# A change to a kernel

A Trainium2 kernel in Tile for eight cores. Each change is traced through the code before it is run; then its result is given, and at the end why.

## The inputs

From the reference program:

~~~python
D_MODEL = 1024
BATCH = 1
SEQ = 256
DEPTH = 1
GRID_W = 64
CTX_LEN = 256
HGRN_HEADS = 4
HGRN_DK = 128
HGRN_DV = 128
HGRN_W = HGRN_HEADS * HGRN_DK
GLA_HEADS = 4
GLA_DK = 64
GLA_DV = 128
GLA_WK = GLA_HEADS * GLA_DK
GLA_WV = GLA_HEADS * GLA_DV
GLA_GATE_RANK = 16
GLA_GATE_NORMALIZER = 16.0
CHUNK = 64
IN_SIZES = (HGRN_W, HGRN_W, HGRN_W, HGRN_W, HGRN_W,
            GLA_WK, GLA_WK, GLA_WV, GLA_GATE_RANK, GLA_GATE_RANK, GLA_WV,
            D_MODEL, D_MODEL)
IN_DIM = sum(IN_SIZES)
N_EXPERTS = 32
TOP_K = 4
D_EXPERT = 1024
SWIGLU_LIMIT = 7.0
SWIGLU_ALPHA = 1.702
MOE_BLOCK = 256
NORM_EPS = 1e-6
kernel_name = "hybrid_hgrn2_gla_moe_prefix_dit"
_drawn_inputs = setup_float32
def setup_float32(seed: int = 0) -> dict:
    key = jax.random.key(0)
    ks = jax.random.split(key, 27)
    nrm = lambda k, shape, s: jax.random.normal(k, shape, jnp.float32) * s
    gain = lambda k, shape: 1.0 + 0.02 * jax.random.normal(k, shape, jnp.float32)
    D, E, F = D_MODEL, N_EXPERTS, D_EXPERT
    return {
        "x": nrm(ks[0], (BATCH, SEQ, D), 1.0),
        "c": nrm(ks[1], (BATCH, D), 1.0),
        "ctx": nrm(ks[2], (BATCH, CTX_LEN, D), 1.0),
        "c_ctx": nrm(ks[3], (D,), 1.0),
        "w_ada": nrm(ks[4], (DEPTH, D, 6 * D), 0.5 * D ** -0.5),
        "b_ada": nrm(ks[5], (DEPTH, 6 * D), 0.01),
        "g_pre_mix": gain(ks[6], (DEPTH, D)),
        "g_post_mix": gain(ks[7], (DEPTH, D)),
        "g_pre_ffn": gain(ks[8], (DEPTH, D)),
        "g_post_ffn": gain(ks[9], (DEPTH, D)),
        "w_in": nrm(ks[10], (DEPTH, D, IN_DIM), D ** -0.5),
        "hgrn_lb": nrm(ks[11], (DEPTH + 1, 2, HGRN_W), 0.1),
        "hgrn_norm_w": gain(ks[12], (DEPTH, HGRN_DV)),
        "gla_gk_w2": nrm(ks[13], (DEPTH, 2, GLA_GATE_RANK, GLA_WK), GLA_GATE_RANK ** -0.5),
        "gla_gk_b": nrm(ks[14], (DEPTH, 2, GLA_WK), 0.1),
        "gla_norm_w": gain(ks[15], (DEPTH, GLA_DV)),
        "w_up_a": nrm(ks[16], (DEPTH, HGRN_W, D), HGRN_W ** -0.5),
        "w_up_b": nrm(ks[17], (DEPTH, GLA_WV, D), GLA_WV ** -0.5),
        "w_o": nrm(ks[18], (DEPTH, D, D), D ** -0.5),
        "w_router": nrm(ks[19], (DEPTH, D, E), D ** -0.5),
        "b_router": nrm(ks[20], (DEPTH, E), 0.01),
        "w_gate": nrm(ks[21], (DEPTH, E, D, F), D ** -0.5),
        "b_gate": nrm(ks[22], (DEPTH, E, F), 0.01),
        "w_up": nrm(ks[23], (DEPTH, E, D, F), D ** -0.5),
        "b_up": nrm(ks[24], (DEPTH, E, F), 0.01),
        "w_down": nrm(ks[25], (DEPTH, E, F, D), F ** -0.5),
        "b_down": nrm(ks[26], (DEPTH, E, D), 0.01),
    }
def setup_float32(seed=0):
    import zlib
    import numpy as np
    out = dict(_drawn_inputs(seed))
    spreads = {}
    factors = {'g_post_mix': 4.354,
     'g_post_ffn': 8.0,
     'hgrn_norm_w': 7.767,
     'gla_norm_w': 4.674,
     'b_router': 2.9,
     'b_gate': 8.0,
     'b_up': 8.0,
     'b_down': 8.0}
    for name, (base, spread) in spreads.items():
        noise = np.random.default_rng([zlib.crc32(name.encode()), seed]).standard_normal(out[name].shape)
        drawn = base * np.exp(spread * noise) if base else spread * noise
        out[name] = __import__('jax').numpy.asarray(drawn.astype(out[name].dtype))
    for name, factor in factors.items():
        out[name] = (out[name] * factor).astype(out[name].dtype)
    return out
def setup_inputs():
    return {k: jnp.asarray(v).astype(jnp.bfloat16) for k, v in setup_float32(0).items()}
~~~

## The kernel

This version passes the check below.

~~~python
import numpy as np
import concourse.bass as bass
import concourse.tile as tile
from concourse import mybir
F32 = mybir.dt.float32
F16 = mybir.dt.float16
BF = mybir.dt.bfloat16
U16 = mybir.dt.uint16
I32 = mybir.dt.int32
AF = mybir.ActivationFunctionType
OP = mybir.AluOpType
AX = mybir.AxisListType
P = 128
EPS = 1e-6
CAP = 128
GROUPS = [list(range(8))]
def input_shard_spec():
    k = ("core_a", "core_b", "hbm")
    e = (None, k, None, None)
    b = (None, k, None)
    return {
        "w_gate": e, "w_up": e, "w_down": e, "b_gate": b, "b_up": b, "b_down": b,
        "w_up_a": (None, None, k), "w_up_b": (None, None, k), "w_o": b,
    }
def _consts():
    p = np.arange(P)[:, None]
    q = np.arange(P)[None, :]
    f32 = [np.eye(P)]
    f32.append(((p // 64 == q // 64) & (p % 16 == q % 16)) * 1.0)
    f32 += [np.where(p < 64, 1.0, -1.0), np.where(p < 64, -1.0, 1.0), np.where(p < 64, 0.0, -1.0), np.where(p < 64, 1.0, 0.0)]
    f16 = [np.eye(P), (p < q) * 1.0, np.broadcast_to(q - 1000.0, (P, P))]
    for ql in range(2):
        f16.append((np.arange(32)[None, :] == ql * 16 + p % 16) * 1.0)
    f16.append(np.concatenate([np.repeat(np.eye(4), P, axis=1), np.zeros((P - 4, 4 * P))]))
    same = p // 64 == q // 64
    msk = [same & (p <= q)] * 4 + [same & (p >= q)] * 4
    cat = lambda l, d: np.ascontiguousarray(np.concatenate(l, axis=1).astype(d))
    return cat(f32, np.float32), cat(f16, np.float16), cat([m * 1 for m in msk], np.uint16)
class Arena:
    def __init__(self, pool, base, end):
        self.pool, self.at, self.end = pool, base, end
    def __call__(self, name, shape, dt, at=None):
        n = int(np.prod(shape[1:])) * SZ[dt]
        n = (n + 31) // 32 * 32
        if at is None:
            at = self.at
            self.at += n
        assert at + n <= self.end, (name, at, n, self.end)
        return self.pool.tile(shape, dt, name=name, tag=name, offset=at)
SZ = {F32: 4, F16: 2, BF: 2, U16: 2, I32: 4}
def kernel(tc, ins, outs):
    nc = tc.nc
    V, A, T, G, S = nc.vector, nc.scalar, nc.tensor, nc.gpsimd, nc.sync
    out = outs[0]
    t32, t16, tmk = _consts()
    ctab, ctab16, ctabm = nc.inline_tensor(t32, name="ctab"), nc.inline_tensor(t16, name="ctab16"), nc.inline_tensor(tmk, name="ctabm")
    SYNC = mybir.DependencyInfo(mybir.DependencyClass.Sync, mybir.DependencyReason.DATA)
    with tc.sbuf_pool(name="sb", bufs=1) as sb, tc.psum_pool(name="ps", bufs=1) as pp, tc.manual_schedule():
        SLOT = 16384
        NS = 10
        XB = NS * SLOT + 11 * 1024 + 512
        hi = Arena(sb, NS * SLOT, XB)
        xa = Arena(sb, XB, 212800)
        lo = Arena(sb, 5 * SLOT, 8 * SLOT)
        lo2 = Arena(sb, 8 * SLOT, NS * SLOT)
        pcount = [0]
        def ps(shape, dt, bank, name=None):
            pcount[0] += 1
            nm = name or f"ps{pcount[0]}"
            return pp.tile(shape, dt, name=nm, tag=nm, offset=bank * 2048)
        def after(ins_, dep):
            tc.add_manual_dep(ins_.ins, dep.ins.name, SYNC, reason="order")
        cc, blocks = [None], []
        def open_(outs_, n):
            blocks.append(tc.collective(replica_groups=GROUPS, shared_outs=[o[:] for o in outs_], sems=n))
            cc[0] = blocks[-1].__enter__()
        def close():
            blocks.pop().__exit__(None, None, None)
        ctb = hi("ctb", [P, 260], F32)
        idf, blk = ctb[:, 0:128], ctb[:, 128:256]
        s_, ns_, nb_, fm_ = (ctb[:, 256 + k : 257 + k] for k in range(4))
        cth = hi("cth", [P, 960], F16)
        idh, tri, iot = cth[:, 0:128], cth[:, 128:256], cth[:, 256:384]
        selR = [cth[:, 384 + 32 * k : 416 + 32 * k] for k in range(2)]
        sel4 = cth[0:4, 448:960].rearrange("p (e n) -> p e n", e=4)
        ones = hi("ones", [P, P], F32)
        oneh = hi("oneh", [P, P], F16)
        idb = hi("idb", [P, P], BF)
        epst = hi("epst", [P, 1], F32)
        vc = lo("vc", [16, P], BF)
        v1 = lo("v1", [56, P], BF)
        v2 = lo("v2", [P, P], BF)
        xt = lo("xt", [P, 4, 1024], BF)
        wada1 = lo("wada1", [P, 8, 256], BF)
        SCR = lo.at
        scr = lo("scr", [P, 1024], BF)
        scr2 = lo("scr2", [P, 1024], BF)
        dg = lo("dg", [P, 2, 4, P], F16)
        ma1 = hi("ma1", [P, 8, 4], F32)
        open_([ma1], 1)
        A.preload_act_table_set("natural_log_exp_and_others")
        pids = S.partition_id()
        pidg = G.partition_id()
        A.dma_start(out=vc[0:8, :], in_=ins["c"][0].rearrange("(k p) -> k p", p=P))
        A.dma_start(out=vc[8:16, :], in_=ins["c_ctx"].rearrange("(k p) -> k p", p=P))
        A.dma_start(out=ctb[:], in_=ctab[:, :])
        wav = ins["w_ada"][0].rearrange("(k p) f -> p k f", p=P)
        S.dma_start(out=wada1[:], in_=wav[:, :, bass.ds(pids * 256, 256)])
        A.dma_start(out=xt[:, 0:2, :], in_=ins["ctx"][0].rearrange("(t p) d -> p t d", p=P))
        S.dma_start(out=v1[8:56, :], in_=ins["b_ada"][0].rearrange("(k p) -> k p", p=P))
        S.dma_start(out=v1[0:8, :], in_=ins["g_pre_mix"][0].rearrange("(k p) -> k p", p=P))
        A.dma_start(out=xt[:, 2:4, :], in_=ins["x"][0].rearrange("(t p) d -> p t d", p=P))
        V.memset(epst[:], EPS)
        V.memset(v2[:], 0.0)
        wiv = ins["w_in"][0].rearrange("(k p) f -> p k f", p=P)
        def pair(dst, lo_, width, reg, n):
            return [S.dma_start(out=dst(d), in_=wiv[:, :, bass.ds(reg + (lo_ + d * width), n)]) for d in range(2)]
        wz = lo("wz", [P, 8, 2, 64], BF)
        wr = lo("wr", [P, 8, 32], BF)
        w2 = lo("w2", [32, P], BF)
        wg = lo("wg", [P, 8, 2, P], BF)
        wq = lo("wq", [P, 8, P], BF)
        wv = lo("wv", [P, 8, 2, 128], BF)
        wog = lo("wog", [P, 8, P], BF)
        wmg = lo("wmg", [P, 8, 2, 128], BF)
        wada2 = lo("wada2", [P, 8, 512], BF)
        G.memset(w2[:], 0.0)
        G.memset(wg[:], 0.0)
        V.memset(ones[:], 1.0)
        V.memset(oneh[:], 1.0)
        G.dma_start(out=w2[0:16, 0:32], in_=ins["gla_gk_w2"][0, 0][:, bass.ds(pidg * 32, 32)])
        G.dma_start(out=w2[16:32, 64:96], in_=ins["gla_gk_w2"][0, 1][:, bass.ds(pidg * 32, 32)])
        G.dma_start(out=v2[32:34, :].rearrange("l (d c) -> l d c", d=2), in_=ins["hgrn_lb"][:, :, bass.ds(pidg * 64, 64)])
        G.dma_start(
            out=v2[34:35, :].rearrange("l (d c) -> l d c", d=2)[:, :, 0:32],
            in_=ins["gla_gk_b"][0:1, :, bass.ds(pidg * 32, 32)],
        )
        HF = lo2.at
        hf = lo2("hf", [P, 8, 256], F32)
        hT = lo2("hT", [P, 8, 512], F16)
        hL = lo2("hL", [P, 8, 256], F16)
        V.tensor_copy(idb[:], idf)
        pc_ = ps([P, 16], BF, 0)
        T.transpose(pc_[:], vc[:], idb[0:16, 0:16])
        ce = hi("ce", [P, 16], F32)
        cf = hi("cf", [P, 16], F32)
        cT = hi("cT", [P, 2, 2, 8], F16)
        A.activation(ce[:], pc_[:], AF.Exp, scale=-1.0)
        V.tensor_scalar(ce[:], ce[:], 1.0, None, OP.add)
        V.reciprocal(ce[:], ce[:])
        V.tensor_tensor(cf[:], pc_[:], ce[:], OP.mult)
        V.tensor_copy(cT[:, 0].rearrange("p a k -> p (a k)"), cf[:])
        V.tensor_tensor(cT[:, 1].rearrange("p a k -> p (a k)"), cf[:], cT[:, 0].rearrange("p a k -> p (a k)"), OP.subtract)
        pm1 = ps([P, 2, 2, 2], F32, 1)
        for j in range(2):
            for k in range(8):
                T.matmul(pm1[:, j].rearrange("p h a -> p (h a)"), lhsT=wada1[:, k, j * 128 : (j + 1) * 128], rhs=cT[:, :, :, k].rearrange("p h a -> p (h a)"), start=k == 0, stop=k == 7)
        md1 = hi("md1", [P, 2, 2], F32)
        V.tensor_copy(md1[:], pm1[:, :, 0])
        V.tensor_tensor(md1[:], md1[:], pm1[:, :, 1], OP.add)
        def send(i, dst, src, **kw):
            return cc[0].remote_dma_broadcast_einops(kw.pop("view", dst), src, remote_sem=cc[0].sems[i], **kw)
        def recv(i, dst, inc):
            cc[0].wait_inc(cc[0].sems[i], inc, acquire=[dst])
        inc = send(0, ma1[:], md1[:].rearrange("p a b -> p (a b)"), repeat="R p f -> S p R f")
        trig1 = cc[0].last_trigger
        recv(0, ma1[:], inc)
        close()
        hp = pids // 2
        sp_ = pids % 2
        hpg = pidg // 2
        v1b = lo("v1b", [26, P], BF)
        mk = xa("mk", [P, 2, 4, P], U16)
        late = [S.dma_start(out=wr[:], in_=wiv[:, :, 3584:3616])]
        late += pair(lambda d: wz[:, :, d, :], 512, 512, pids * 64, 64)
        late += pair(lambda d: wv[:, :, d, :], 1536, 1536, hp * 128, 128)
        late += pair(lambda d: wg[:, :, d, 0:32], 2560, 256, pids * 32, 32)
        late += [S.dma_start(out=wq[:, :, 0:64], in_=wiv[:, :, bass.ds(pids * 64, 64)])]
        late += [S.dma_start(out=wada2[:], in_=wav[:, :, bass.ds(pids * 512 + 2048, 512)])]
        late += [S.dma_start(out=wog[:], in_=wiv[:, :, bass.ds(hp * 128 + sp_ * (3616 - 2048) + 2048, 128)])]
        late += pair(lambda d: wmg[:, :, d, :], 4128, 1024, pids * 128, 128)
        for d in late[:3]:
            after(d, trig1)
        G.dma_start(out=cth[:], in_=ctab16[:, :])
        G.dma_start(out=mk[:], in_=ctabm[:, :].rearrange("p (d c i) -> p d c i", d=2, c=4))
        for r, nm in ((0, "g_post_mix"), (8, "g_pre_ffn"), (16, "g_post_ffn")):
            G.dma_start(out=v1b[r : r + 8, :], in_=ins[nm][0].rearrange("(k p) -> k p", p=P))
        G.dma_start(out=v1b[24:25, :], in_=ins["hgrn_norm_w"][:, :])
        G.dma_start(out=v1b[25:26, :], in_=ins["gla_norm_w"][:, :])
        slots = []
        loads = []
        def load(e, m, at, paced=True):
            w = sb.tile([P, 8, 1024], BF, name=f"ew{len(slots)}", tag=f"ew{len(slots)}", offset=at)
            src = ins[("w_gate", "w_up", "w_down")[m]][0, e].rearrange("(k p) f -> p k f", p=P)
            for q in range(8):
                d = S.dma_start(out=w[:, q : q + 1, :], in_=src[:, q : q + 1, :])
                if paced:
                    after(d, loads[-4] if len(loads) >= 4 else late[8 + len(loads)])
                    loads.append(d)
            slots.append(w)
            return w
        xw = Arena(sb, 212800 - 7168, 212800)
        wup = xw("wup", [P, 8, 128], BF)
        wo = xw("wo", [P, 1024], BF)
        S.dma_start(out=wup[:, 0:4, :], in_=ins["w_up_a"][0].rearrange("(k p) f -> p k f", p=P))
        S.dma_start(out=wup[:, 4:8, :], in_=ins["w_up_b"][0].rearrange("(k p) f -> p k f", p=P))
        S.dma_start(out=wo[:], in_=ins["w_o"][0])
        xs = xw("xs", [P, 256], BF)
        for b in range(2):
            for q in range(4):
                S.dma_start(out=xs[b * 64 + q * 16 : b * 64 + q * 16 + 16, :], in_=ins["x"][0, bass.ds(pids * 16 + 128 * b, 16), q * 256 : q * 256 + 256])
        wrt = xw("wrt", [P, 8, 32], BF)
        S.dma_start(out=wrt[:], in_=ins["w_router"][0].rearrange("(k p) e -> p k e", p=P))
        brt = xw("brt", [32, 32], BF)
        S.dma_start(out=brt[:], in_=ins["b_router"][0:1, :].broadcast_to([32, 32]))
        ws = [load(i // 3, i % 3, i * SLOT) for i in range(5)]
        wrf = xw("wrf", [P, 8, 32], F32)
        ssq = hi("ssq", [P, 4], F32)
        rst = hi("rst", [P, 4], F32)
        for t in range(4):
            if t % 2 == 0:
                A.activation(scr[:], xt[:, t, :], AF.Square, accum_out=ssq[:, t : t + 1])
            else:
                V.scalar_tensor_tensor(scr2[:], xt[:, t, :], 1.0, xt[:, t, :], OP.mult, OP.mult, accum_out=ssq[:, t : t + 1])
        A.activation(rst[:], ssq[:], AF.Ln, scale=1.0 / 1024, bias=epst[:])
        A.activation(rst[:], rst[:], AF.Exp, scale=-0.5)
        for t in range(4):
            V.tensor_scalar(dg[:, 0, t, :], idf, rst[:, t : t + 1], None, OP.mult)
        for t in range(4):
            V.scalar_tensor_tensor(dg[:, 1, t, :], idf, rst[:, t : t + 1], dg[:, 0, t, :], OP.mult, OP.subtract)
        pv1 = ps([P, 56], BF, 2)
        T.transpose(pv1[:], v1[:], idb[0:56, 0:56])
        vec1 = hi("vec1", [P, 56], F32)
        V.tensor_copy(vec1[:], pv1[:])
        bada = vec1[:, 8:56]
        pv2 = ps([P, P], BF, 3)
        T.transpose(pv2[:], v2[:], idb[:])
        vec2 = hi("vec2", [P, 3], F32)
        V.tensor_copy(vec2[:], pv2[:, 32:35])
        ab = hi("ab", [P, 2, 2, 8], F32)
        t1 = hi("t1", [P, 2, 8], F32)
        mav = ma1[:].rearrange("p r (j w) -> p w (r j)", j=2)
        V.tensor_tensor(ab[:, 1], mav[:, :, 0:8], bada[:, 0:8].unsqueeze(1).broadcast_to([P, 2, 8]), OP.add)
        V.tensor_tensor(t1[:], mav[:, :, 8:16], bada[:, 8:16].unsqueeze(1).broadcast_to([P, 2, 8]), OP.add)
        V.scalar_tensor_tensor(ab[:, 0], t1[:], 1.0, vec1[:, 0:8].unsqueeze(1).broadcast_to([P, 2, 8]), OP.add, OP.mult)
        G.tensor_copy(wg[:, :, :, 64:96], wg[:, :, :, 0:32])
        G.tensor_copy(wq[:, :, 64:128], wq[:, :, 0:64])
        for k in range(8):
            pt = ps([P, 512], F32, (k + 4) % 8)
            for t in (2, 3, 0, 1):
                for l_ in range(2):
                    T.matmul(pt[:, t * 128 : (t + 1) * 128], lhsT=xt[:, t, k * 128 : (k + 1) * 128], rhs=dg[:, l_, t, :], start=l_ == 0, stop=l_ == 1)
            A.activation(hf[:, k, :], pt[:, 256:512], AF.Identity, scale=ab[:, 0, 0, k : k + 1], bias=ab[:, 1, 0, k : k + 1])
            V.tensor_scalar(hT[:, k, 0:256], pt[:, 0:256], ab[:, 0, 1, k : k + 1], ab[:, 1, 1, k : k + 1], OP.mult, OP.add)
            V.tensor_copy(hT[:, k, 256:512], hf[:, k, :])
        for k in range(0, 8, 2):
            G.tensor_tensor(hL[:, k : k + 2, :], hf[:, k : k + 2, :], hT[:, k : k + 2, 256:512], OP.subtract)
        ma2 = hi("ma2", [P, 8, 4], F32)
        gsn = lo2("gsn", [P, 8, 2, 16], F32)
        grc = lo2("grc", [P, 8, 32], F32)
        orc = lo2("orc", [P, 8, 64], F32)
        open_([ma2, grc, orc], 3)
        lb = hi("lb", [P, 4], F32)
        V.tensor_tensor(lb[:, 0:1], vec2[:, 1:2], vec2[:, 0:1], OP.subtract)
        A.activation(lb[:, 0:1], lb[:, 0:1], AF.Exp)
        V.tensor_scalar(lb[:, 0:1], lb[:, 0:1], 1.0, None, OP.add)
        V.reciprocal(lb[:, 1:2], lb[:, 0:1])
        V.tensor_scalar(lb[:, 2:3], lb[:, 1:2], -1.0, 1.0, OP.mult, OP.add)
        V.tensor_scalar(lb[:, 3:4], lb[:, 1:2], 1.0, None, OP.subtract)
        lb0, oml, nom = lb[:, 1:2], lb[:, 2:3], lb[:, 3:4]
        gkb = vec2[:, 2:3]
        ngkb = hi("ngkb", [P, 1], F32)
        V.tensor_scalar(ngkb[:], gkb, -1.0, None, OP.mult)
        def proj(psl, w, movs):
            n = 8 * len(movs)
            for i in range(n):
                T.matmul(psl, lhsT=w(i % 8), rhs=movs[i // 8](i % 8), start=i == 0, stop=i == n - 1)
        allt = lambda k: hT[:, k, :]
        xtok = lambda k: hT[:, k, 256:512]
        xlow = lambda k: hL[:, k, :]
        vsb = xa("vsb", [P, 4, 256], F16)
        def proj_v(half):
            pv = ps([P, 2, 256], F32, 5 + half)
            for t2 in range(2):
                t = half * 2 + t2
                n = 16 if half else 8
                for i in range(n):
                    st = hL[:, i % 8, t2 * 128 : (t2 + 1) * 128] if i >= 8 else hT[:, i, t * 128 : (t + 1) * 128]
                    T.matmul(pv[:, t2, :], lhsT=st, rhs=wv[:, i % 8].rearrange("p d c -> p (d c)"), start=i == 0, stop=i == n - 1)
            return pv
        pr = ps([32, 512], F32, 1)
        pz = ps([P, 512], F32, 0)
        for k in range(8):
            T.matmul(pr[:], lhsT=wr[:, k, :], rhs=allt(k), start=k == 0, stop=k == 7)
            T.matmul(pz[:], lhsT=wz[:, k].rearrange("p d c -> p (d c)"), rhs=allt(k), start=k == 0, stop=k == 7)
        rT = lo("rT", [32, 512], F16, at=SCR)
        A.copy(rT[:], pr[:])
        pgk = ps([P, 512], F32, 2)
        proj(pgk[:], lambda k: wg[:, k, 1, :], [allt])
        pgg = ps([P, 512], F32, 3)
        T.matmul(pgg[:], lhsT=w2[:], rhs=rT[:], start=True, stop=True)
        pq = ps([P, 2, 256], F32, 4)
        proj(pq[:, 0, :], lambda k: wq[:, k, :], [xtok, xlow])
        proj(pq[:, 1, :], lambda k: wg[:, k, 0, :], [xtok, xlow])
        pv0 = proj_v(0)
        pv1_ = proj_v(1)
        ws.append(load(1, 2, 5 * SLOT))
        pm2 = ps([P, 4, 2], F32, 7)
        for j in range(4):
            for k in range(8):
                T.matmul(pm2[:, j], lhsT=wada2[:, k, j * 128 : (j + 1) * 128], rhs=cT[:, :, 0, k], start=k == 0, stop=k == 7)
        G_ = xa("G_", [P, 2, 512], F32)
        CU = xa("CU", [P, 2, 512], F32)
        KEY = xa("KEY", [P, 2, 512], F32)
        QT = xa("QT", [P, 2, 256], F32)
        EA = xa.at
        ea, eb, la, tn = (xa(n, [P, 512], F32) for n in ("ea", "eb", "la", "tn"))
        one512 = xa("one512", [P, 512], BF)
        V.memset(one512[:], 1.0)
        AA = G_
        A.activation(ea[:], pz[:], AF.Exp, scale=-1.0)
        A.activation(eb[:], pgg[:], AF.Exp, scale=-1.0, bias=ngkb[:])
        V.tensor_scalar(ea[:], ea[:], 1e30, None, OP.min)
        V.tensor_scalar(eb[:], eb[:], 1e30, None, OP.min)
        A.activation(la[:], ea[:], AF.Ln, bias=1.0)
        A.activation(ea[:], ea[:], AF.Ln, scale=lb0, bias=1.0)
        A.activation(eb[:], eb[:], AF.Ln, bias=1.0)
        V.tensor_scalar(tn[:], pgg[:], gkb, 1.0 / 16, OP.add, OP.mult)
        V.tensor_tensor(G_[:, 0, :], ea[:], la[:], OP.subtract)
        A.activation(la[:], la[:], AF.Exp, scale=-1.0)
        G.tensor_scalar(KEY[:, 0, :], la[:], nom, oml, OP.mult, OP.add)
        V.tensor_tensor_scan(CU[:, 0, :], one512[:], G_[:, 0, :], 0.0, OP.mult, OP.add)
        V.scalar_tensor_tensor(AA[:, 0], G_[:, 0], nb_, CU[:, 0], OP.mult, OP.add)
        V.scalar_tensor_tensor(G_[:, 1, :], eb[:], -1.0 / 16, tn[:], OP.mult, OP.min)
        V.tensor_tensor_scan(CU[:, 1, :], one512[:], G_[:, 1, :], 0.0, OP.mult, OP.add)
        V.scalar_tensor_tensor(AA[:, 1], G_[:, 1], nb_, CU[:, 1], OP.mult, OP.add)
        A.copy(KEY[:, 1, :], pgk[:])
        A.copy(QT[:, 0, :], pq[:, 0, :])
        A.mul(QT[:, 1, :], pq[:, 1, :], 0.125)
        W4D = [P, 2, 4, 64]
        v4 = lambda ap: ap.rearrange("p u (c t) -> p u c t", c=4)
        bc = lambda r: r[:].unsqueeze(3).broadcast_to(W4D)
        midc = hi("midc", [P, 2, 4], F32)
        RM = xa.at
        rm = xa("rm", [P, 2, 256], F32)
        V.tensor_copy(midc[:], AA[:, :, 256 + 32 : 512 : 64])
        V.tensor_tensor(v4(rm[:]), v4(AA[:, :, 256:512]), bc(midc), OP.subtract)
        V.tensor_scalar(rm[:], rm[:], 80.0, -80.0, OP.min, OP.max)
        BD = hi("BD", [P, 2, 5], F32)
        G.tensor_copy(BD[:], CU[:, :, 255:512:64])
        RS = hi("RS", [P, 2, 4], F32)
        RE = hi("RE", [P, 2, 4], F32)
        bE = hi("bE", [P, 2], F32)
        G.tensor_scalar(bE[:], BD[:, :, 0], fm_, None, OP.mult)
        for dst, l_ in ((RE, 1), (RS, 0)):
            G.tensor_copy(dst[0:64], BD[0:64, :, l_ : l_ + 4])
            G.tensor_copy(dst[64:128], BD[64:128, :, 1 - l_ : 5 - l_])
        XS = hi("XS", [P, 2, 4], F32)
        XE = hi("XE", [P, 2, 4], F32)
        DC = hi("DC", [P, 2, 4], F32)
        G.tensor_tensor(XE[:], midc[:], RE[:], OP.subtract)
        G.tensor_tensor(XS[:], midc[:], RS[:], OP.subtract)
        G.tensor_tensor(DC[:], BD[:, :, 1:5], BD[:, :, 0:4], OP.subtract)
        hq = Arena(sb, HF, HF + 8192)
        kdc = hq("kdc", [P, 2, 256], F32)
        kct = hq("kct", [P, 2, 256], F16)
        qA = hq("qA", [P, 2, 256], F32)
        kA = hq("kA", [P, 2, 256], F32)
        qS = hq("qS", [P, 2, 256], F16)
        kE = lo2("kE", [P, 2, 256], F16)
        for u in range(2):
            A.activation(kdc[:, u, :], AA[:, u, 0:256], AF.Exp, scale=ns_, bias=bE[:, u : u + 1])
        A.activation(kA[:], rm[:], AF.Exp, scale=ns_)
        A.activation(XE[:], XE[:], AF.Exp, scale=ns_)
        A.activation(qA[:], rm[:], AF.Exp, scale=s_)
        A.activation(XS[:], XS[:], AF.Exp, scale=s_)
        A.activation(DC[:], DC[:], AF.Exp)
        A.copy(vsb[:, 0:2, :], pv0[:])
        A.copy(vsb[:, 2:4, :], pv1_[:])
        V.tensor_tensor(kA[:], kA[:], KEY[:, :, 256:512], OP.mult)
        V.tensor_tensor(v4(kE[:]), v4(kA[:]), bc(XE), OP.mult)
        V.tensor_tensor(qA[:], qA[:], QT[:], OP.mult)
        G.tensor_tensor(kct[:], kdc[:], KEY[:, :, 0:256], OP.mult)
        G.tensor_tensor(v4(qS[:]), v4(qA[:]), bc(XS), OP.mult)
        md2 = hi("md2", [P, 4], F32)
        V.tensor_copy(md2[:], pm2[:, :, 0])
        V.tensor_tensor(md2[:], md2[:], pm2[:, :, 1], OP.add)
        pkt = [ps([P, 4, P], F16, 2), ps([P, 4, P], F16, 7)]
        kT = lo2("kT", [P, 8, P], F16)
        sm = lo2("sm", [P, 2, 4, P], F16)
        G.memset(sm[:], 0.0)
        inc = send(0, ma2[:], md2[:], repeat="R p f -> S p R f")
        recv(0, ma2[:], inc)
        G.tensor_copy(wrf[:], wrt[:])
        pss = [ps([P, 2, 2, P], F32, d) for d in range(2)]
        def turn(i, src):
            for u in range(2):
                for t in range(2):
                    T.transpose(pkt[i][:, u * 2 + t, :], src[:, u, t * 128 : (t + 1) * 128], idh)
            A.copy(kT[:, 4 - 4 * i : 8 - 4 * i], pkt[i][:])
        turn(1, kct)
        turn(0, kE)
        pkv = [ps([P, 2, 2, P], F32, 4 + par) for par in range(2)]
        for u in range(2):
            for t in range(2):
                for par in range(2):
                    r = slice(par * 64, par * 64 + 64)
                    T.matmul(pkv[par][:, u, t, :], lhsT=kT[r, 4 + u * 2 + t, :], rhs=vsb[r, 2 + t, u * 128 : (u + 1) * 128], start=True, stop=True)
        psc = ps([P, 2, P], F32, 3)
        for u in range(2):
            for t in range(2):
                T.matmul(psc[:, u, :], lhsT=kT[:, u * 2 + t, :], rhs=vsb[:, t, u * 128 : (u + 1) * 128], start=t == 0, stop=t == 1)
        for d in range(2):
            for u in range(2):
                for t in range(2):
                    r = slice(d * 64, d * 64 + 64)
                    cs = slice(t * 128, t * 128 + 128)
                    T.matmul(pss[d][:, u, t, :], lhsT=kA[r, u, cs], rhs=qA[r, u, cs], start=True, stop=True)
        pg1 = ps([P, 256], F32, 2, name="pg1")
        proj(pg1[:], lambda k: wog[:, k, :], [xtok, xlow])
        ST = lo2("ST", [P, 2, 4, P], F16)
        V.tensor_copy(ST[0:64, :, 0, :], psc[0:64])
        V.tensor_copy(ST[64:128, :, 3, :], psc[64:128])
        for step in range(3):
            for u in range(2):
                c = step
                V.scalar_tensor_tensor(
                    ST[0:64, u, c + 1, :], ST[0:64, u, c, :], DC[0:64, u, c : c + 1], pkv[c % 2][0:64, u, c // 2, :], OP.mult, OP.add
                )
                c = 3 - step
                V.scalar_tensor_tensor(
                    ST[64:128, u, c - 1, :], ST[64:128, u, c, :], DC[64:128, u, c : c + 1], pkv[c % 2][64:128, u, c // 2, :], OP.mult, OP.add
                )
            if step < 2:
                V.copy_predicated(sm[:, step], mk[:, step], pss[step][:].rearrange("p u t i -> p (u t) i"))
        po = ps([P, 2, 256], F32, 6)
        osn = xa("osn", [P, 8, 2, 2, 16], F32, at=RM)
        gv4 = lambda ap: ap.rearrange("p (b s t) -> p s b t", b=2, s=8)
        for u in range(2):
            for t in range(2):
                o_ = po[:, u, t * 128 : (t + 1) * 128]
                vv_ = vsb[:, 2 + t, u * 128 : (u + 1) * 128]
                T.matmul(o_, lhsT=vv_, rhs=sm[:, 0, u * 2 + t, :], start=True, stop=False)
                T.matmul(o_, lhsT=vv_, rhs=sm[:, 1, u * 2 + t, :], start=False, stop=True)
                for c2 in range(2):
                    c = t * 2 + c2
                    T.matmul(
                        po[:, u, c * 64 : c * 64 + 64], lhsT=ST[:, u, c, :], rhs=qS[:, u, c * 64 : c * 64 + 64], start=False, stop=True,
                        skip_group_check=True,
                    )
        ge = xa("ge", [P, 3, 256], F32, at=EA)
        def sig(dst, src):
            A.activation(dst, src, AF.Exp, scale=-1.0)
            A.activation(dst, dst, AF.Ln, bias=1.0)
            A.activation(dst, dst, AF.Exp, scale=-1.0)
        sig(ge[:, 2, :], pg1[:])
        V.tensor_tensor(gsn[:], gv4(ge[:, 2, :]), gv4(pg1[:]), OP.mult)
        inc1 = send(1, grc[:], gsn[:].rearrange("p s b t -> p s (b t)"), rearrange="R p S f -> S p R f")
        V.tensor_copy(osn[:, :, 0], gv4(po[:, 0, :]))
        A.copy(osn[:, :, 1], gv4(po[:, 1, :]))
        inc = send(2, orc[:], osn[:].rearrange("p s u b t -> p s (u b t)"), rearrange="R p S f -> S p R f")
        recv(1, grc[:], inc1)
        recv(2, orc[:], inc)
        close()
        pg0 = ps([P, 2, 256], F32, 0)
        for d in range(2):
            proj(pg0[:, d, :], lambda k: wmg[:, k, d, :], [xtok])
        sig(ge[:, 0:2, :], pg0[:])
        sgT = ge[:, 0:2, :]
        xm = Arena(sb, XB + 4096, 212800)
        b4 = xm("b4", [P, 3, 1024], BF)
        selb = xm("selb", [P, 4, P], BF)
        V.memset(b4[:], 0.0)
        for i, nm in enumerate(("b_gate", "b_up", "b_down")):
            A.dma_start(out=b4[0:4, i, :], in_=ins[nm][0])
        G.tensor_copy(selb[:].rearrange("p e n -> p (e n)"), cth[:, 448:960])
        pv3 = ps([P, 26], BF, 3)
        T.transpose(pv3[:], v1b[:], idb[0:26, 0:26])
        vec3 = hi("vec3", [P, 26], F32)
        V.tensor_copy(vec3[:], pv3[:])
        ws.append(load(2, 0, 6 * SLOT))
        ws.append(load(2, 1, 7 * SLOT))
        mo = hi("mo", [P, 32], F32)
        V.tensor_tensor(mo[:], ma2[:].rearrange("p r f -> p (r f)"), bada[:, 16:48], OP.add)
        vv = hi("vv", [P, 4, 2, 4], F32)
        qh = lambda ap: ap.rearrange("p (q h) -> p h q", h=2)
        V.tensor_tensor(vv[:, 0], qh(mo[:, 0:8]), qh(vec3[:, 0:8]), OP.mult)
        V.scalar_tensor_tensor(vv[:, 1], qh(mo[:, 16:24]), 1.0, qh(vec3[:, 8:16]), OP.add, OP.mult)
        V.tensor_copy(vv[:, 2], qh(mo[:, 8:16]))
        V.tensor_tensor(vv[:, 3], qh(mo[:, 24:32]), qh(vec3[:, 16:24]), OP.mult)
        vlh = xa("vlh", [P, 8, 2, 4, 16], F32, at=EA + 4096)
        for b in range(2):
            V.tensor_copy(vlh[:, :, b], vv[:].rearrange("p v h q -> p (v h) q").unsqueeze(3).broadcast_to([P, 8, 4, 16]))
        vbc = hi("vbc", [P, 4, 256], F32)
        gt1g, sc2g, sh2, gt2g = (vbc[:, i, :] for i in range(4))
        mx = Arena(sb, HF, HF + 20 * 1024)
        mx2 = Arena(sb, HF + 24 * 1024, HF + 31 * 1024)
        roA = mx("roA", [P, 8, 256], F16)
        mrc = mx("mrc", [P, 2, 1024], F16)
        open_([roA, mrc], 2)
        ov = orc[:].rearrange("p (h s) (u t) -> p h s u t", s=2, u=2)
        om = mx("om", [P, 2, 4, 32], F32)
        for u in range(2):
            V.tensor_tensor(om[:, u], ov[:, :, 0, u, :], ov[:, :, 1, u, :], OP.add)
        osq = mx("osq", [P, 256], F32)
        omf = om[:].rearrange("p u h t -> p (u h t)")
        A.activation(osq[:], omf, AF.Square)
        pss_ = ps([P, 256], F32, 0)
        T.matmul(pss_[:], lhsT=ones[:], rhs=osq[:], start=True, stop=True)
        rr = mx("rr", [P, 256], F32)
        A.activation(rr[:], pss_[:], AF.Ln, scale=1.0 / 128, bias=epst[:])
        A.activation(rr[:], rr[:], AF.Exp, scale=-0.5)
        gv = grc[:].rearrange("p (h u) t -> p u h t", u=2)
        for u in range(2):
            V.scalar_tensor_tensor(om[:, u], om[:, u], vec3[:, 24 + u : 25 + u], gv[:, u], OP.mult, OP.mult)
        ro = mx("ro", [P, 256], F16)
        V.tensor_tensor(ro[:], omf, rr[:], OP.mult)
        recv(0, roA[:], send(0, roA[:], ro[:], repeat="R p f -> S p R f"))
        py = ps([P, 2, 256], F32, 1)
        for u in range(2):
            for h in range(4):
                i = u * 4 + h
                T.matmul(
                    py[:, u, :].rearrange("p (b r t) -> p r b t", b=2, r=8), lhsT=wup[:, i, :],
                    rhs=roA[:, :, i * 32 : i * 32 + 32].rearrange("p r (b t) -> p r b t", b=2), start=h == 0, stop=h == 3,
                )
        pvv = [ps([P, 4, 128], F32, 2), ps([P, 4, 128], F32, 3)]
        for i in range(8):
            T.matmul(pvv[i // 4][:, i % 4, :], lhsT=vlh[:, i].rearrange("p b q t -> p (b q t)"), rhs=idf, start=True, stop=True)
        yg = mx("yg", [P, 2, 256], F32)
        V.tensor_tensor(yg[:], sgT, py[:], OP.mult)
        zT = mx("zT", [P, 256], F16)
        V.tensor_tensor(zT[:], yg[:, 0], yg[:, 1], OP.add)
        msn = mx("msn", [P, 2, 1024], F16)
        for b in range(2):
            for h in range(2):
                pm = ps([P, 512], F32, 4 + b * 2 + h)
                T.matmul(pm[:], lhsT=zT[:, b * 128 : (b + 1) * 128], rhs=wo[:, h * 512 : (h + 1) * 512], start=True, stop=True)
                (V.tensor_copy if h else A.copy)(msn[:, b, h * 512 : (h + 1) * 512], pm[:])
        def reduce8(dst_bank, i, src, dst):
            recv(i, dst[:], send(i, dst[:], src[:], rearrange="R (S t) b f -> S (R t) b f"))
            pr_ = ps([P, 256], F32, dst_bank)
            for j in range(4):
                b, qh = j // 2, j % 2
                for ql in range(2):
                    q = qh * 2 + ql
                    T.matmul(pr_[32 * j : 32 * j + 32, :], lhsT=selR[ql], rhs=dst[:, b, q * 256 : q * 256 + 256], start=ql == 0, stop=ql == 1)
            return pr_
        def rstd(src, name, bank, arena):
            sq = arena(name + "q", [P, 256], F32)
            ss = arena(name + "s", [P, 1], F32)
            A.activation(sq[:], src, AF.Square, accum_out=ss[:])
            p_ = ps([P, 1], F32, bank)
            T.matmul(p_[:], lhsT=blk, rhs=ss[:], start=True, stop=True)
            r_ = arena(name + "r", [P, 1], F32)
            A.activation(r_[:], p_[:], AF.Ln, scale=1.0 / 1024, bias=epst[:])
            A.activation(r_[:], r_[:], AF.Exp, scale=-0.5)
            return r_[:]
        for i in range(2):
            A.copy(vbc[:, 2 * i : 2 * i + 2, :].rearrange("p v f -> p (v f)"), pvv[i][:].rearrange("p a f -> p (a f)"))
        pmr = reduce8(6, 1, msn, mrc)
        close()
        htok = xm("htok", [P, 2, 1024], F16, at=XB)
        Wm = xm("Wm", [P, 2, 4], F32)
        open_([htok, Wm], 2)
        r1 = rstd(pmr[:], "r1", 7, mx2)
        mg = mx2("mg", [P, 256], F32)
        V.tensor_tensor(mg[:], pmr[:], gt1g, OP.mult)
        x1 = hi("x1", [P, 256], F32)
        V.scalar_tensor_tensor(x1[:], mg[:], r1, xs[:], OP.mult, OP.add)
        r2 = rstd(x1[:], "r2", 0, mx2)
        V.tensor_tensor(mg[:], x1[:], sc2g, OP.mult)
        h2 = mx2("h2", [P, 256], F32)
        V.scalar_tensor_tensor(h2[:], mg[:], r2, sh2, OP.mult, OP.add)
        h2h = mx2("h2h", [P, 256], F16)
        A.copy(h2h[:], h2[:])
        inch = send(
            0, htok[:], h2h[:].rearrange_multi_partition("(c t) f -> c t f", t=16), view=htok[:].rearrange("p b (q f) -> p (b q) f", q=4),
            repeat="R c t f -> S (R t) c f",
        )
        pht = ps([P, 2, P], F32, 1)
        for c in range(2):
            T.transpose(pht[:, c, :], h2[:, c * 128 : (c + 1) * 128], idf)
        hTr = mx2("hTr", [P, 2, 4, 2, 16], F32)
        for c in range(2):
            (V.tensor_copy if c else A.copy)(hTr[:, c].rearrange("p q b t -> p b q t"), pht[:, c].rearrange("p (b q t) -> p b q t", b=2, q=4))
        plg = ps([32, 32], F32, 2)
        for k in range(8):
            q, c = k // 2, k % 2
            T.matmul(
                plg[:], lhsT=hTr[:, c, q].rearrange("p b t -> p (b t)"), rhs=wrf[:, k, :], start=k == 0, stop=k == 7
            )
        lg = mx2("lg", [32, 32], F32)
        V.tensor_tensor(lg[:], plg[:], brt[:], OP.add)
        m8 = mx2("m8", [32, 8], F32)
        V.max(m8[:], lg[:])
        nm = mx2("nm", [32, 1], F32)
        V.tensor_scalar(nm[:], m8[:, 0:1], -1.0, None, OP.mult)
        ex = mx2("ex", [32, 32], F32)
        A.activation(ex[:], lg[:], AF.Exp, bias=nm[:])
        wts = mx2("wts", [32, 32], F32)
        sm_ = mx2("sm_", [32, 1], F32)
        V.scalar_tensor_tensor(wts[:], lg[:], m8[:, 3:4], ex[:], OP.is_ge, OP.mult, accum_out=sm_[:])
        V.reciprocal(sm_[:], sm_[:])
        V.tensor_scalar(wts[:], wts[:], sm_[:], None, OP.mult)
        incw = send(1, Wm[:], wts[:].rearrange_multi_partition("(b t) e -> b t e", b=2), rearrange="R b t (S e) -> S (R t) b e")
        pA = [ps([P, 4, CAP], F32, 4 + i, name=f"pA{i}") for i in range(2)]
        pgu = [ps([P, 2, 2, CAP], F32, 6 + i, name=f"pgu{i}") for i in range(2)]
        for p_ in pgu:
            V.memset(p_[:], 0.0)
        recv(0, htok[:], inch)
        recv(1, Wm[:], incw)
        close()
        ws += [load(i // 3, i % 3, (i % NS) * SLOT) for i in range(8, 12)]
        Wh = xm("Wh", [P, 2, 4], F16)
        M = xm("M", [P, 2, 4], F16)
        V.tensor_scalar(M[:], Wm[:], 0.0, None, OP.is_gt)
        ppos = ps([P, 3, 4], F32, 3)
        T.matmul(ppos[:, 2, :], lhsT=oneh[:], rhs=M[:, 0, :], start=True, stop=False)
        T.matmul(ppos[:, 2, :], lhsT=oneh[:], rhs=M[:, 1, :], start=False, stop=True)
        T.matmul(ppos[:, 0, :], lhsT=tri, rhs=M[:, 0, :], start=True, stop=True)
        T.matmul(ppos[:, 1, :], lhsT=tri, rhs=M[:, 1, :], start=True, stop=False)
        T.matmul(ppos[:, 1, :], lhsT=oneh[:], rhs=M[:, 0, :], start=False, stop=True)
        cnt = xm("cnt", [1, 8], I32)
        cmx = xm("cmx", [1, 1], F32)
        pos = xm("pos", [P, 2, 4], F32)
        Sx = xm("Sx", [P, 4, 2, CAP], BF)
        V.tensor_scalar(cnt[:, 0:4], ppos[0:1, 2, :], 1.0, float(CAP), OP.max, OP.min)
        V.scalar_tensor_tensor(pos[:], M[:], -1000.0, ppos[:, 0:2, :], OP.mult, OP.add)
        def places(e):
            for b in range(2):
                V.tensor_scalar(Sx[:, e, b, :], iot, pos[:, b, e : e + 1], None, OP.is_equal)
        places(0)
        V.tensor_reduce(cmx[:], ppos[0:1, 2, :], AX.X, OP.max)
        V.tensor_copy(cnt[:, 4:5], cmx[:])
        V.tensor_copy(Wh[:], Wm[:])
        for e in range(1, 4):
            places(e)
        regs = {}
        def count(e):
            n_e = T.value_load(cnt[0:1, e : e + 1], min_val=1, max_val=CAP)
            regs[e] = T.shape_register(e)
            T.move_shape([regs[e]], [[(1, n_e)]])
        SGMAX = float(1.0 / (1.0 + np.exp(-1.702 * 7.0)))
        xg = [xm(f"xg{i}", [P, 8, CAP], BF) for i in range(4)]
        Px = xm("Px", [P, 4, 2, P], BF)
        act = [xm(f"act{i}", [P, 8, CAP], BF) for i in range(2)]
        yT = xm("yT", [P, 8, CAP], F16)
        yw = [xm("yw0", [P, 1024], F16)]
        wn = xm("wn", [P, 4], F32)
        tmp = [[xm(f"{v}{i}", [P, 2, CAP], F16) for v in ("gm", "uc", "sg", "tt")] for i in range(2)]
        flat = lambda p_: p_[:].rearrange("p a n -> p (a n)")
        def gather(e, pg):
            for h in range(2):
                for k in range(4):
                    for b in range(2):
                        d0 = (h * 4 + k) * 128
                        T.matmul(pg[h][:, k, :], lhsT=htok[:, b, d0 : d0 + 128], rhs=Sx[:, e, b, :], start=b == 0, stop=b == 1)
                (V.tensor_copy if h else A.copy)(xg[e][:, h * 4 : h * 4 + 4, :], pg[h][:])
        def weights(es, pw):
            for e in es:
                for b in range(2):
                    T.matmul(pw[:, e : e + 1], lhsT=Sx[:, e, b, :], rhs=Wh[:, b, e : e + 1], start=b == 0, stop=b == 1)
            V.tensor_copy(wn[:, es[0] : es[-1] + 1], pw[:, es[0] : es[-1] + 1])
        def lists(es, pt_):
            for e in es:
                for b in range(2):
                    T.matmul(pt_[:, (e - es[0]) * 2 + b, :], lhsT=Sx[:, e, b, :], rhs=idh, start=True, stop=True)
            A.copy(Px[:, es[0] : es[-1] + 1].rearrange("p e b n -> p (e b) n"), pt_[:, 0 : 2 * len(es)])
        def gate_up(e, fp, sh):
            pg = pgu[fp % 2]
            wj = ws[e * 3 : e * 3 + 2]
            for f2 in range(2):
                fs = slice((fp * 2 + f2) * 128, (fp * 2 + f2 + 1) * 128)
                for j in range(2):
                    T.matmul(sh(pg[:, j, f2, :]), lhsT=b4[:, j, fs], rhs=sh(selb[:, e, :]), start=True, stop=False)
                    for k in range(8):
                        T.matmul(sh(pg[:, j, f2, :]), lhsT=wj[j][:, k, fs], rhs=sh(xg[e][:, k, :]), start=False, stop=k == 7)
            gm, uc, sg, tt = tmp[fp % 2]
            A.activation(sg[:], pg[:, 0], AF.Sigmoid, scale=1.702)
            V.tensor_scalar(gm[:], pg[:, 0], 7.0, None, OP.min)
            V.tensor_scalar(uc[:], pg[:, 1], 7.0, -7.0, OP.min, OP.max)
            V.scalar_tensor_tensor(tt[:], uc[:], 1.0, gm[:], OP.add, OP.mult)
            V.scalar_tensor_tensor(act[e % 2][:, fp * 2 : fp * 2 + 2, :], sg[:], SGMAX, tt[:], OP.min, OP.mult)
        def evac_y(e):
            y = yw[e % 2]
            A.activation(y[:, 0:512], flat(pA[0]), AF.Copy, scale=wn[:, e : e + 1])
            V.tensor_scalar(y[:, 512:1024], flat(pA[1]), wn[:, e : e + 1], None, OP.mult)
        def down_T(e, sh):
            wd = ws[e * 3 + 2]
            for d in range(8):
                o_ = sh(pA[d // 4][:, d % 4, :])
                T.matmul(o_, lhsT=b4[:, 2, d * 128 : d * 128 + 128], rhs=sh(selb[:, e, :]), start=True, stop=False)
                for f in range(8):
                    T.matmul(o_, lhsT=wd[:, f, d * 128 : d * 128 + 128], rhs=sh(act[e % 2][:, f, :]), start=False, stop=f == 7)
            A.copy(yT[:, 0:4, :], pA[0][:])
            V.tensor_copy(yT[:, 4:8, :], pA[1][:])
        def turn_y(e):
            for d in range(8):
                T.matmul(pA[d // 4][:, d % 4, :], lhsT=yT[:, d, :], rhs=idh, start=True, stop=True)
            evac_y(e)
        def down(e):
            wd = ws[e * 3 + 2]
            for h in range(2):
                T.matmul(flat(pA[h]), lhsT=sel4[:, e, :], rhs=b4[0:4, 2, h * 512 : (h + 1) * 512], start=True, stop=False)
            for f in range(8):
                for h in range(2):
                    T.matmul(flat(pA[h]), lhsT=act[e % 2][:, f, :], rhs=wd[:, f, h * 512 : (h + 1) * 512], start=False, stop=f == 7)
            evac_y(e)
        pac = []
        def combine(e, first):
            for h in range(2):
                for b in range(2):
                    T.matmul(
                        pac[b * 2 + h][:], lhsT=Px[:, e, b, :], rhs=yw[e % 2][:, h * 512 : (h + 1) * 512], start=first, stop=True,
                        skip_group_check=True,
                    )
        dyn = lambda e: (lambda ap: ap.shape_from_register(regs[e]))
        pG = [ps([P, 4, CAP], F32, i, name=f"pG{i}") for i in range(2)]
        gather(0, pG)
        gather(1, pA)
        count(0)
        gate_up(0, 0, dyn(0))
        gather(2, pG)
        gate_up(0, 1, dyn(0))
        gather(3, pA)
        count(1)
        gate_up(0, 2, dyn(0))
        weights(range(4), ps([P, 4], F32, 3)[:])
        lists([0, 1], ps([P, 4, P], F32, 2)[:])
        gate_up(0, 3, dyn(0))
        lists([2, 3], ps([P, 4, P], F32, 1)[:])
        count(2)
        gate_up(1, 0, dyn(1))
        gate_up(1, 1, dyn(1))
        down_T(0, dyn(0))
        count(3)
        over = nc.values_load(cnt[0:1, 4:5], min_val=0, max_val=256)
        gate_up(1, 2, dyn(1))
        gate_up(1, 3, dyn(1))
        turn_y(0)
        fin = Arena(sb, 2 * SLOT, 4 * SLOT)
        yw.append(fin("yw1", [P, 1024], F16))
        pac += [ps([P, 512], F32, i, name=f"pac{i}") for i in range(4)]
        gate_up(2, 0, dyn(2))
        gate_up(2, 1, dyn(2))
        combine(0, True)
        down_T(1, dyn(1))
        gate_up(2, 2, dyn(2))
        gate_up(2, 3, dyn(2))
        turn_y(1)
        frc = fin("frc", [P, 2, 1024], F16)
        oall = fin("oall", [P, 2, 1024], BF)
        fsn = fin("fsn", [P, 2, 1024], F16)
        down_T(2, dyn(2))
        combine(1, False)
        turn_y(2)
        gate_up(3, 0, dyn(3))
        combine(2, False)
        for fp in range(1, 4):
            gate_up(3, fp, dyn(3))
        down(3)
        combine(3, False)
        def evac_f():
            for b in range(2):
                for h in range(2):
                    (V.tensor_copy if h else A.copy)(fsn[:, b, h * 512 : (h + 1) * 512], pac[b * 2 + h][:])
        evac_f()
        with tc.If(over > CAP, preferred_fallthrough_block=False):
            same = lambda ap: ap
            V.tensor_scalar(pos[:], pos[:], float(-CAP), None, OP.add)
            for e in range(4):
                places(e)
            for e in range(4):
                gather(e, pA)
                for m in range(3):
                    ws[e * 3 + m] = load(e, m, (4 + m) * SLOT, False)
                for fp in range(4):
                    gate_up(e, fp, same)
                weights([e], flat(pA[0]))
                lists([e], pA[1][:])
                down(e)
                combine(e, False)
            evac_f()
        A.preload_act_table_set("natural_log_exp_and_others")
        open_([frc, oall], 2)
        pfr = reduce8(4, 0, fsn, frc)
        r3 = rstd(pfr[:], "r3", 5, fin)
        fo = fin("fo", [P, 256], F32)
        V.tensor_tensor(fo[:], pfr[:], gt2g, OP.mult)
        fob = fin("fob", [P, 256], BF)
        V.scalar_tensor_tensor(fob[:], fo[:], r3, x1[:], OP.mult, OP.add)
        inc = send(
            1, oall[:], fob[:].rearrange_multi_partition("(c t) f -> c t f", t=16), view=oall[:].rearrange("p b (q f) -> p (b q) f", q=4),
            repeat="R c t f -> S (R t) c f",
        )
        recv(1, oall[:], inc)
        close()
        S.dma_start(out=out[0, 0:128, :], in_=oall[:, 0, :])
        A.dma_start(out=out[0, 128:256, :], in_=oall[:, 1, :])
~~~

## The check

Each version is built for the chip and then run in the instruction-level simulator with its race detector on. The run must end, and the outputs must be finite and agree with the reference within bounds. A version can fail by a data race, a semaphore race, a deadlock, NaN or inf, wrong values, a read of memory that it has not written, or a refusal by the build. The simulator fills memory that was never written with NaN and refuses most reads of bytes that still belong to an earlier tile. Tile gives a tile its slot at its first write; tiles of one tag take their slots in the order in which the code first writes them, while other ready work may be reordered; a deadlock over slots is found when the kernel is built.

## Change 1, to the kernel above

~~~diff
--- before.py
+++ after.py
@@ -31,7 +31,7 @@
     f16 = [np.eye(P), (p < q) * 1.0, np.broadcast_to(q - 1000.0, (P, P))]
     for ql in range(2):
         f16.append((np.arange(32)[None, :] == ql * 16 + p % 16) * 1.0)
-    f16.append(np.concatenate([np.repeat(np.eye(4), P, axis=1), np.zeros((P - 4, 4 * P))]))
+    f16.append(np.concatenate([np.repeat(np.eye(4), P, axis=1), np.zeros((28, 4 * P)), np.ones((1, 4 * P)), np.zeros((P - 33, 4 * P))]))
     same = p // 64 == q // 64
     msk = [same & (p <= q)] * 4 + [same & (p >= q)] * 4
     cat = lambda l, d: np.ascontiguousarray(np.concatenate(l, axis=1).astype(d))
@@ -471,6 +471,7 @@
         b4 = xm("b4", [P, 3, 1024], BF)
         selb = xm("selb", [P, 4, P], BF)
         V.memset(b4[:], 0.0)
+        V.memset(b4[32:33, 1, :], 1.0)
         for i, nm in enumerate(("b_gate", "b_up", "b_down")):
             A.dma_start(out=b4[0:4, i, :], in_=ins[nm][0])
         G.tensor_copy(selb[:].rearrange("p e n -> p (e n)"), cth[:, 448:960])
@@ -636,11 +637,15 @@
         V.tensor_copy(Wh[:], Wm[:])
         for e in range(1, 4):
             places(e)
-        regs = {}
+        regs, vregs, aregs = {}, {}, {}
         def count(e):
             n_e = T.value_load(cnt[0:1, e : e + 1], min_val=1, max_val=CAP)
             regs[e] = T.shape_register(e)
             T.move_shape([regs[e]], [[(1, n_e)]])
+            for eng, rg in ((V, vregs), (A, aregs)):
+                m_e = eng.value_load(cnt[0:1, e : e + 1], min_val=1, max_val=CAP)
+                rg[e] = eng.shape_register(e)
+                eng.move_shape([rg[e]], [[(1, m_e), (CAP, 2)]])
         SGMAX = float(1.0 / (1.0 + np.exp(-1.702 * 7.0)))
         xg = [xm(f"xg{i}", [P, 8, CAP], BF) for i in range(4)]
         Px = xm("Px", [P, 4, 2, P], BF)
@@ -648,7 +653,9 @@
         yT = xm("yT", [P, 8, CAP], F16)
         yw = [xm("yw0", [P, 1024], F16)]
         wn = xm("wn", [P, 4], F32)
-        tmp = [[xm(f"{v}{i}", [P, 2, CAP], F16) for v in ("gm", "uc", "sg", "tt")] for i in range(2)]
+        tmp = [xm(f"tmp{i}", [P, 4, 2, CAP], F16) for i in range(2)]
+        for t_ in tmp:
+            G.memset(t_[:], 0.0)
         flat = lambda p_: p_[:].rearrange("p a n -> p (a n)")
         def gather(e, pg):
             for h in range(2):
@@ -667,6 +674,11 @@
                 for b in range(2):
                     T.matmul(pt_[:, (e - es[0]) * 2 + b, :], lhsT=Sx[:, e, b, :], rhs=idh, start=True, stop=True)
             A.copy(Px[:, es[0] : es[-1] + 1].rearrange("p e b n -> p (e b) n"), pt_[:, 0 : 2 * len(es)])
+        same = lambda ap: ap
+        later = []
+        def flush():
+            while later:
+                later.pop(0)()
         def gate_up(e, fp, sh):
             pg = pgu[fp % 2]
             wj = ws[e * 3 : e * 3 + 2]
@@ -676,12 +688,21 @@
                     T.matmul(sh(pg[:, j, f2, :]), lhsT=b4[:, j, fs], rhs=sh(selb[:, e, :]), start=True, stop=False)
                     for k in range(8):
                         T.matmul(sh(pg[:, j, f2, :]), lhsT=wj[j][:, k, fs], rhs=sh(xg[e][:, k, :]), start=False, stop=k == 7)
-            gm, uc, sg, tt = tmp[fp % 2]
-            A.activation(sg[:], pg[:, 0], AF.Sigmoid, scale=1.702)
-            V.tensor_scalar(gm[:], pg[:, 0], 7.0, None, OP.min)
-            V.tensor_scalar(uc[:], pg[:, 1], 7.0, -7.0, OP.min, OP.max)
-            V.scalar_tensor_tensor(tt[:], uc[:], 1.0, gm[:], OP.add, OP.mult)
-            V.scalar_tensor_tensor(act[e % 2][:, fp * 2 : fp * 2 + 2, :], sg[:], SGMAX, tt[:], OP.min, OP.mult)
+            gm, uc, sg, tt = (tmp[fp % 2][:, i] for i in range(4))
+            va, vv_ = (lambda ap: ap.shape_from_register(aregs[e])), (lambda ap: ap.shape_from_register(vregs[e]))
+            if sh is same:
+                va = vv_ = same
+            A.activation(va(sg), va(pg[:, 0]), AF.Sigmoid, scale=1.702)
+            V.tensor_scalar(vv_(gm), vv_(pg[:, 0]), 7.0, None, OP.min)
+            V.tensor_scalar(vv_(uc), vv_(pg[:, 1]), 8.0, -6.0, OP.min, OP.max)
+            if False:
+                G.tensor_tensor(tt, uc, gm, OP.mult)
+            else:
+                V.tensor_tensor(tt, uc, gm, OP.mult)
+            flush()
+            later.append(lambda: V.scalar_tensor_tensor(act[e % 2][:, fp * 2 : fp * 2 + 2, :], sg, SGMAX, tt, OP.min, OP.mult))
+            if sh is same or fp == 3 or e == 3:
+                flush()
         def evac_y(e):
             y = yw[e % 2]
             A.activation(y[:, 0:512], flat(pA[0]), AF.Copy, scale=wn[:, e : e + 1])
@@ -767,7 +788,6 @@
                     (V.tensor_copy if h else A.copy)(fsn[:, b, h * 512 : (h + 1) * 512], pac[b * 2 + h][:])
         evac_f()
         with tc.If(over > CAP, preferred_fallthrough_block=False):
-            same = lambda ap: ap
             V.tensor_scalar(pos[:], pos[:], float(-CAP), None, OP.add)
             for e in range(4):
                 places(e)
~~~

### Trace

1. Diff, hunk by hunk.
 - `_consts`: the last fp16 block becomes 4 identity rows, 28 zero rows, one row of ones, then `P - 33` zero rows.
 - `V.memset(b4[32:33, 1, :], 1.0)` touches one partition of `b4`.
 - `count(e)`: value loads, shape registers and `move_shape` are added on V and A.
 - `tmp`: eight [P,2,128] fp16 tiles become two [P,4,2,128] tiles, each zeroed on G.
 - `same` moves up; `later` and `flush` are new.
 - `gate_up`: register-shaped sigmoid and clamps, new clamp bounds, a plain multiply, and the `act` write deferred.
 - The old `same` inside the `If` is removed.

2. Constants. Rows: 4 + 28 + 1 + 95 = 128, width 512, so the concatenation still gives [128, 512]. The ones sit at row 32. `selb` copies `cth[:, 448:960]`, so `selb[32, e, :]` is 1 for every expert. `sel4` is `cth[0:4, ...]` and never sees row 32.

3. Does row 32 leak into the gate or the down bias? The contraction in `T.matmul(sh(pg[:, j, f2, :]), lhsT=b4[:, j, fs], rhs=sh(selb[:, e, :]), ...)` runs over 128 partitions. `b4` is zeroed first, then only index 1 of partition 32 becomes 1.0, and the DMAs write only `b4[0:4, i, :]`. For j=0 row 32 adds 0·1, for j=1 it adds 1·1, and for `b4[:, 2, ...]` in `down_T` it adds 0. The up half therefore holds u+1 and the others are unchanged. The two memsets overlap on V and the tile records both writes. One SBUF partition starting at 32 begins a quadrant.

4. Algebra. Before: (clip(u,-7,7)+1)·min(g,7). Now pg[:,1] is u+1, clipped to [-6, 8], which equals clip(u,-7,7)+1, then multiplied by `gm`. The difference is that fp16 rounding falls on uc+1 instead of uc, a relative error near 2^-11, below that of the bf16 `act`. The overflow path shares `b4` and `selb`, so it has the same offset. Values agree.

5. Space of `tmp`. Old: 8 × 512 = 4096 bytes. New: 2 × 2048 = 4096. Positions from `xm`, starting at 175616+4096=179712: b4 to 185856, selb to 186880, six 32-byte-or-less items (Wm, Wh, M, cnt, cmx, pos) to 187072, Sx to 189120, xg to 197312, Px to 199360, act to 203456, yT to 205504, yw0 to 207552, wn to 207584, tmp0 to 209632, tmp1 to 211680. The end is 212800, so it fits.

6. The G memset now comes first on those bytes. Who held them? `xw` starts at 205632: wup to 207680, wo to 209728, xs to 210240, wrt to 210752, brt to 210816, wrf to 211840. Their last reads are the `py` matmuls, the `pm` matmuls, the `x1` op, the G copy to `wrf`, the `lg` add and the `plg` matmuls. All precede the memset in the code, so the memset depends only on earlier work. G's earlier instructions also precede the memset in the code, and none of those readers needs the memset, so no cycle arises. GpSimd writes SBUF here, not PSUM.

7. Loads and registers. `cnt[:, 0:4]` is written by V, clamped to 1..128, before any `count`; V and A read it as tracked tile reads. First uses: `count(0)` before `gate_up(0,0)`; `count(1)` before `gate_up(0,2)` and used at `gate_up(1,0)`; `count(2)` before `gate_up(1,0)`; `count(3)` before `gate_up(1,2)` and used at `gate_up(3,0)`. Every `aregs[e]` and `vregs[e]` exists before use, and each e has its own register.

8. Shape `[(1, m_e), (CAP, 2)]`. `pg[:, 0]` is [P,2,128] with steps 128 and 1; `tmp[...][:, i]` has the same element steps. Could the order of the pairs be backwards? Read either way, the pairs name f2·128+n for n < m_e, and source and destination share one register, so counts and pairing match. The Trainium skill's vector-state page states that a written count must equal the promised one; here both sides are the same shape. Whether V and A accept shape registers is not shown; the printed code only shows T doing so. This remains a residual risk.

9. Unwritten columns. With m_e = 30, sg, gm and uc columns 30..127 are not written by `gate_up`. The `tensor_tensor` to `tt` and the `act` write read all 128. `G.memset(t_[:], 0.0)` covers all four planes of both tiles, so the first trip reads zeros and later trips read finite remains of an earlier expert. `pg` itself was zeroed whole by `V.memset(p_[:], 0.0)`.

10. Do stale columns reach a result? `down_T` reads `sh(act...)`, only the first n columns. `down(3)` reads all of `act[1]`; stale rows are finite, `wn` is 0 for places without a token, and `Px` columns there are 0. Nothing is added to `pac`.

11. Deferral. (0,0): list empty, append fp0. (0,1): tmp1 ops, flush fp0, append fp1. (0,2): A and V rewrite tmp0 after fp0's read has been emitted; flush fp1, append fp2. (0,3): flush fp2, append fp3, flush because fp==3. Each lambda holds its own call's e, fp, sg, tt. `down_T(0)` comes after `gate_up(1,1)`; act[0] was finished in (0,3). Experts 1 and 2 behave the same. `gate_up(2,0)`'s deferred write to act[0] is emitted in (2,1), after `down_T(0)`. Expert 3 flushes each time, so `down(3)` and the `If` start with an empty list.

12. Does a write of tmp0 by A in (0,2) race V's deferred read of (0,0)? The read is recorded earlier in program order on the same tile, so the write gets a wait. A single tile for four planes can only add waits, not lose them. A and V both read bank `pgu`; the PSUM page names such pairs as collisions. The pair (sigmoid, then min) existed on the same tile, and bank tracking orders two engines on one bank.

13. `sh is same`: the `If` passes the kernel-level `same`, the very object `gate_up` compares, so va and vv_ are the identity there. The `if False:` branch emits nothing on G.

14. Operand rules. `tt`, `uc`, `gm` all start at partition 0 in SBUF; clamps take one PSUM input and write fp16 to SBUF. Legal.

15. No fault is found in the printed lines. The riskiest new access is the full-width read of partly written `tmp`, closed by the G memset. What stays open is register-shaped operands on V and A. The forecast is that the version passes.

Verdict before the run: it passes the check (chance of passing: 77 in 100).

### Result

The version passed the check.

## Why change 1 passed

A near version read memory that it had not written, or went out of bounds:

~~~text
concourse.bass_interp.WorkerFailure: Worker process crashed during simulation: 1 (exit code 1), 2 (exit code 1), 3 (exit code 1), 4 (exit code 1), 6 (exit code 1), 7 (exit code 1), 8 (exit code 1)
Worker 1 raised RuntimeError: Attempt to read data for sbuf tensor uc0_1026 (id: 153) accessed memory that's potentially conflicting with
- wo_211 (line 49, id: 40)
(The other workers' errors are in this exception's `raised`, and on stderr.)
~~~

From that version to this one:

~~~diff
--- before.py
+++ after.py
@@ -654,5 +654,7 @@
         yw = [xm("yw0", [P, 1024], F16)]
         wn = xm("wn", [P, 4], F32)
-        tmp = [[xm(f"{v}{i}", [P, 2, CAP], F16) for v in ("gm", "uc", "sg", "tt")] for i in range(2)]
+        tmp = [xm(f"tmp{i}", [P, 4, 2, CAP], F16) for i in range(2)]
+        for t_ in tmp:
+            G.memset(t_[:], 0.0)
         flat = lambda p_: p_[:].rearrange("p a n -> p (a n)")
         def gather(e, pg):
@@ -687,17 +689,17 @@
                     for k in range(8):
                         T.matmul(sh(pg[:, j, f2, :]), lhsT=wj[j][:, k, fs], rhs=sh(xg[e][:, k, :]), start=False, stop=k == 7)
-            gm, uc, sg, tt = tmp[fp % 2]
+            gm, uc, sg, tt = (tmp[fp % 2][:, i] for i in range(4))
             va, vv_ = (lambda ap: ap.shape_from_register(aregs[e])), (lambda ap: ap.shape_from_register(vregs[e]))
             if sh is same:
                 va = vv_ = same
-            A.activation(va(sg[:]), va(pg[:, 0]), AF.Sigmoid, scale=1.702)
-            V.tensor_scalar(vv_(gm[:]), vv_(pg[:, 0]), 7.0, None, OP.min)
-            V.tensor_scalar(vv_(uc[:]), vv_(pg[:, 1]), 8.0, -6.0, OP.min, OP.max)
+            A.activation(va(sg), va(pg[:, 0]), AF.Sigmoid, scale=1.702)
+            V.tensor_scalar(vv_(gm), vv_(pg[:, 0]), 7.0, None, OP.min)
+            V.tensor_scalar(vv_(uc), vv_(pg[:, 1]), 8.0, -6.0, OP.min, OP.max)
             if False:
-                G.tensor_tensor(tt[:], uc[:], gm[:], OP.mult)
+                G.tensor_tensor(tt, uc, gm, OP.mult)
             else:
-                V.tensor_tensor(tt[:], uc[:], gm[:], OP.mult)
+                V.tensor_tensor(tt, uc, gm, OP.mult)
             flush()
-            later.append(lambda: V.scalar_tensor_tensor(act[e % 2][:, fp * 2 : fp * 2 + 2, :], sg[:], SGMAX, tt[:], OP.min, OP.mult))
+            later.append(lambda: V.scalar_tensor_tensor(act[e % 2][:, fp * 2 : fp * 2 + 2, :], sg, SGMAX, tt, OP.min, OP.mult))
             if sh is same or fp == 3 or e == 3:
                 flush()
~~~

The weakest place is the pair of full-width reads behind register-shaped writes. `A.activation(va(sg), ...)`, `vv_(gm)` and `vv_(uc)` write only the first n of 128 columns in each half, while `V.tensor_tensor(tt, uc, gm, OP.mult)` and the later `act` write read all of them. Columns past n must already belong to `tmp` and be finite. `for t_ in tmp:` with `G.memset(t_[:], 0.0)` ensures both.

The near version lacked that memset and had separate tiles. Its message says a read for `uc0_1026` conflicts with `wo_211`: the unwritten columns of `uc0` still counted as `wo`'s bytes. Recounting the arena, the old `uc0` would start 512 bytes after 207584, at 208096, inside `wo` (207680 to 209728). The message does not name the instruction, but the reader can only be the `tt` multiply, since no other emitted instruction reads `uc`. The rule comes from the message and the check: bytes never written by the new tile stay the earlier tile's.

In the kernel before the change all four tiles were written at full width, without registers, which protected them. The `+1` folded into `b4[32:33, 1, :]`, with bounds 8 and -6, preserves the product up to fp16 rounding.

The trace in hindsight. The forecast was right, and step 9 decided it: partial writes, full reads, closed by `G.memset(t_[:], 0.0)`. Step 6 placed `wo` under the new tiles, and its byte ranges recount correctly: `tmp0` covers 207584 to 209632, overlapping `wup`'s tail and `wo`.

Step 2, "The ones sit at row 32", recounts: 4 + 28 = 32. Step 5's sum to 211680 recounts.

One detail of step 10 is false: "`Px` columns there are 0" names the wrong axis. `lists` computes `Px` with `lhsT=Sx[:, e, b, :]` and `rhs=idh`, so places lie on its partitions and tokens on its columns, and it is the rows of empty places that are 0. The step's conclusion holds.

Step 8 rested on unprinted builder behaviour: whether V and A accept register shapes. The run settles that for build and simulator; the chip is not run. Step 12 relied on Tile's tracking of tiles and banks, which the run does not contradict.

To carry over. When a change makes a producer write only a register-given part of a tile that a consumer still reads in full, check that some earlier instruction writes the whole tile, particularly where its bytes overlap an older tile.
